# Block: stick-breaking attention, gated delta rule, memory cross-attention, product-key expert retrieval

A Trainium2 kernel in Tile, and a series of changes to it. Each change is traced through the code, then its result is given.

The kernel handles 1024 tokens in three groups of 256, 384 and 384, and for each group runs token mixing, cross attention over 256 memory columns and routing to experts. Projections on the TensorEngine use high and low float32r halves from `split`; ScalarE evaluates the exponentials and logarithms, VectorE most of the elementwise work. The delta rule is cut into chunks of 128 tokens whose `inverse` and `scan` are Python generators interleaved by `run`, even chunks using the `z` PSUM tiles and odd ones the `acc` tiles. Groups 0 and 1 gather expert rows by indirect DMA from indices kept in DRAM scratch, while the last group multiplies with all experts. Tracked tile dependencies and pool slots order the work; the page "SBUF — State Buffer" of the Trainium skill puts the usable SBUF at about 208 KiB per partition.

## The inputs

The reference program's inputs, by name, type and shape:

~~~text
x: float32 [1, 1024, 1024]
mem: float32 [1, 256, 1024]
g_mix: float32 [1, 1024]
w_in: float32 [1, 1024, 5640]
gdn_conv: float32 [1, 4, 1536]
gdn_a_log: float32 [1, 4]
gdn_dt_bias: float32 [1, 4]
gdn_norm_g: float32 [1, 128]
w_sb_up: float32 [1, 512, 1024]
w_gdn_up: float32 [1, 512, 1024]
w_mix_out: float32 [1, 1024, 1024]
g_cross: float32 [1, 1024]
g_mem: float32 [1, 1024]
w_cq: float32 [1, 1024, 1024]
w_ckv: float32 [1, 1024, 2048]
w_co: float32 [1, 1024, 1024]
g_peer: float32 [1, 1024]
w_pq: float32 [1, 1024, 2048]
peer_subkeys: float32 [1, 8, 2, 128, 128]
peer_u: float32 [1, 16384, 1024]
peer_v: float32 [1, 16384, 1024]
g_final: float32 [1024]
~~~

## The kernel

This version passes the check below.

~~~python
from contextlib import ExitStack
from itertools import chain as _chain
import concourse.bass as bass
import concourse.tile as tile
from concourse import mybir
from concourse._compat import with_exitstack
F32 = mybir.dt.float32
F32R = mybir.dt.float32r
BF = mybir.dt.bfloat16
I32 = mybir.dt.int32
U32 = mybir.dt.uint32
U16 = mybir.dt.uint16
AF = mybir.ActivationFunctionType
OP = mybir.AluOpType
AX = mybir.AxisListType
PSUM = bass.MemoryType.PSUM
DRAM = bass.MemoryType.DRAM
P = 128
D = 1024
SEQ = 1024
NMEM = 256
GROUPS = ((0, 256), (256, 384), (640, 384))
NDENSE = 1
TMAX = max(n for _, n in GROUPS)
KD = D // P
EPS = 1e-6
NSLOT = 128
NEG = -1e30
C_ID, C_SB, C_DEC, C_TRI, C_NONE, C_MEAN, C_ONE, C_HMEAN, C_CUM, C_PAIR, C_LT = range(11)
NCST = C_LT + 7
O_SB, O_G, O_Z, O_B, O_A, O_GS, O_GG = 0, 1536, 3072, 3584, 3588, 3592, 4616
@with_exitstack
def block_kernel(ctx: ExitStack, tc: tile.TileContext, x_t, mem_t, gains, cst, sel, eye, w_in, conv, a_log,
                 dt_bias, gdn_g, w_sb, w_gdn, w_mix, w_cq, w_ckv, w_co, w_pq, subk, peer_u, peer_v, peer_ut,
                 g_final, out):
    nc = tc.nc
    act, vec, pe, pool, sp = nc.scalar, nc.vector, nc.tensor, nc.gpsimd, nc.sync
    def open_pool(name, bufs=1, space=None, side=None, where=ctx):
        kw = {}
        if space is not None:
            kw["space"] = space
        if side is not None:
            kw["side"] = side
        return where.enter_context(tc.tile_pool(name=name, bufs=bufs, **kw))
    dram = open_pool("dram", space=DRAM)
    const = open_pool("const")
    wp = open_pool("wp", 2)
    gp = open_pool("gp", 1)
    pp = open_pool("pp", 2, PSUM)
    pz = open_pool("pz", 2, PSUM)
    pa = open_pool("pa", 2, PSUM)
    px = open_pool("px", 2, PSUM)
    def copy(o, i, scale=1.0):
        return act.activation(o, i, AF.Copy, scale=scale)
    def func(o, i, f, **kw):
        return act.activation(o, i, f, **kw)
    def stt(o, a, s, b, op0, op1):
        return vec.scalar_tensor_tensor(out=o, in0=a, scalar=s, in1=b, op0=op0, op1=op1)
    def split(hi, lo, src, scale=1.0):
        copy(hi, src, scale)
        if scale == 1.0:
            vec.tensor_sub(lo, src, hi)
        else:
            stt(lo, src, scale, hi, OP.mult, OP.subtract)
    def sigmoid(o, i):
        func(o, i, AF.Exp, scale=-1.0)
        func(o, o, AF.Ln, bias=1.0)
        func(o, o, AF.Exp, scale=-1.0)
    def rsqrt(o, i):
        func(o, i, AF.Ln, bias=epsc)
        func(o, o, AF.Exp, scale=-0.5)
    def acc_keep(o, lhsT, rhs, start):
        pe.matmul(o, lhsT=lhsT, rhs=rhs, start=start, stop=True, skip_group_check=True)
    def z_tile():
        return pz.tile([P, 512], F32, name="z")
    def a_tile():
        return pa.tile([P, 512], F32, name="acc")
    def j_tile():
        return pp.tile([P, 512], F32, name="pj")
    def by4(t):
        return t.rearrange("p (h t) -> p h t", h=4)
    def run(*its):
        its = list(its)
        while its:
            for it in list(its):
                if next(it, run) is run:
                    its.remove(it)
    cs = const.tile([P, NCST, P], F32, name="cs")
    sp.dma_start(cs, cst)
    ident = cs[:, C_ID]
    gn = const.tile([P, 4, KD], F32, name="gn")
    sp.dma_start(gn, gains)
    sl = const.tile([4, 4, P], F32, name="sl")
    sp.dma_start(sl, sel)
    cv = const.tile([P, 12, 4], F32, name="cv")
    sp.dma_start(cv, conv)
    gg = const.tile([P, 1], F32, name="gg")
    sp.dma_start(gg, gdn_g)
    ab = const.tile([4, 2], F32, name="ab")
    sp.dma_start(ab[:, 0:1], a_log)
    sp.dma_start(ab[:, 1:2], dt_bias)
    gf = const.tile([P, 512], F32, name="gf")
    for h in range(2):
        sp.dma_start(gf[64 * h:64 * h + 64], bass.AP(tensor=g_final.tensor, offset=g_final.offset + 512 * h,
                                                     ap=[[0, 64], [1, 512]]))
    ey = const.tile([P, 32, 32], F32, name="ey")
    sp.dma_start(ey.rearrange("p a b -> p (a b)"), bass.AP(tensor=eye.tensor, offset=eye.offset, ap=[[0, P], [1, 1024]]))
    epsc = const.tile([P, 1], F32, name="epsc")
    vec.memset(epsc, EPS)
    act.preload_act_table_set("natural_log_exp_and_others")
    neg_a = const.tile([4, 1], F32, name="neg_a")
    func(neg_a, ab[:, 0:1], AF.Exp)
    vec.tensor_scalar(neg_a, neg_a, -1.0, None, op0=OP.mult)
    idb = const.tile([P, P], BF, name="idb")
    vec.tensor_copy(idb, ident)
    mk = const.tile([P, 2, P], BF, name="mk")
    vec.tensor_copy(mk, cs[:, C_SB:C_SB + 2])
    trir = const.tile([P, 2, P], F32R, name="trir")
    vec.tensor_copy(trir, cs[:, C_TRI:C_TRI + 2])
    io16 = const.tile([P, 16], BF, name="io16")
    pool.iota(io16, pattern=[[1, 16]], base=0, channel_multiplier=0, allow_small_or_imprecise_dtypes=True)
    state = [const.tile([P, 4, P], F32, name=f"state{i}") for i in range(2)]
    vec.memset(state[0], 0.0)
    tail = const.tile([P, 12, 3], F32, name="tail")
    vec.memset(tail, 0.0)
    k_sc = dram.tile([P, 4, SEQ], F32, name="k_sc")
    v_sc = dram.tile([P, SEQ // P, 512], F32, name="v_sc")
    mk_sc = dram.tile([P, KD, NMEM], F32, name="mk_sc")
    mv_sc = dram.tile([P, 2, D], F32, name="mv_sc")
    gate_sc = dram.tile([len(GROUPS), 20, P, TMAX], F32, name="gate_sc")
    xn_sc = dram.tile([SEQ, D], F32, name="xn_sc")
    xr_sc = dram.tile([SEQ, D], F32, name="xr_sc")
    id_sc = dram.tile([SEQ, NSLOT], I32, name="id_sc")
    it_sc = dram.tile([SEQ // P, NSLOT, P], I32, name="it_sc")
    gt_sc = dram.tile([SEQ, NSLOT], F32, name="gt_sc")
    g_sc = dram.tile([P, P, TMAX], F32, name="g_sc")
    def norm_t(hi, lo, tmp, xs, gi, n, keep=None):
        ps = a_tile()[:, :n]
        for k in range(KD):
            sq = tmp.tile([P, n], F32, name="sq")
            func(sq, xs(k), AF.Square)
            pe.matmul(ps, lhsT=cs[:, C_MEAN], rhs=sq, start=k == 0, stop=k == KD - 1)
        rs = tmp.tile([P, n], F32, name="rs", bufs=1)
        rsqrt(rs, ps)
        for k in range(KD):
            y = tmp.tile([P, n], F32, name="sq") if keep is None else keep[:, k]
            stt(y, xs(k), gn[:, gi, k:k + 1], rs, OP.mult, OP.mult)
            split(hi[:, k], lo[:, k], y)
    def mm3(ps, wh, wl, hi, lo, kt):
        i = 0
        for k in range(kt):
            for a, b in ((wh, hi), (wl, hi), (wh, lo)):
                pe.matmul(ps, lhsT=a[:, k], rhs=b[:, k], start=i == 0, stop=i == 3 * kt - 1)
                i += 1
    def proj(w, col0, ncol, hi, lo, n, kt=KD):
        wv = w.rearrange("(k p) c -> p k c", p=P)
        for c in range(0, ncol, P):
            raw = wp.tile([P, KD, P], F32, name="raw", bufs=3)
            sp.dma_start(raw[:, :kt], wv[:, :, col0 + c:col0 + c + P])
            wh = wp.tile([P, KD, P], F32R, name="wh")
            wl = wp.tile([P, KD, P], F32R, name="wl")
            split(wh[:, :kt], wl[:, :kt], raw[:, :kt])
            ps = j_tile()[:, :n]
            mm3(ps, wh, wl, hi, lo, kt)
            yield c // P, ps
    def memory_kv():
        with ExitStack() as es:
            mp = open_pool("mp", 1, where=es)
            tmp = open_pool("mt", 2, where=es)
            mt = mp.tile([P, KD, NMEM], F32, name="mt")
            sp.dma_start(mt, mem_t.rearrange("(k p) m -> p k m", p=P))
            hi, lo = mp.tile([P, KD, NMEM], F32R, name="mhi"), mp.tile([P, KD, NMEM], F32R, name="mlo")
            norm_t(hi, lo, tmp, lambda k: mt[:, k], 2, NMEM)
            mv = mp.tile([P, 2, D], F32, name="mt")
            for i, ps in proj(w_ckv, 0, 2 * D, hi, lo, NMEM):
                e = tmp.tile([P, NMEM], F32, name="me")
                copy(e, ps)
                if i < KD:
                    sp.dma_start(mk_sc[:, i], e)
                else:
                    pt = z_tile()
                    for b in range(2):
                        pe.transpose(pt[:, b * P:(b + 1) * P], e[:, b * P:(b + 1) * P], ident)
                    vec.tensor_copy(mv[:, :, (i - KD) * P:(i - KD + 1) * P],
                                    pt[:, :2 * P].rearrange("p (b c) -> p b c", b=2))
            sp.dma_start(mv_sc, mv)
    xt_v = x_t.rearrange("(k p) t -> p k t", p=P)
    def stick(tmp, kT, vN, qT, sbo, e, qb, t0, on_act):
        r = slice(64 * e, 64 * e + 64)
        qs = slice(qb * P - t0, (qb + 1) * P - t0)
        car, oT_ = a_tile(), a_tile()
        for kb in range(qb, -1, -1):
            ks = slice(kb * P, (kb + 1) * P)
            z = z_tile()
            for h in range(4):
                acc_keep(z[:, h * P:(h + 1) * P], kT[r, h, ks], qT[r, h, qs], h == 0)
            if kb == qb:
                acc_keep(by4(z), idb, mk[:, 0, None, :].to_broadcast([P, 4, P]), False)
            l = tmp.tile([P, 512], F32, name="l")
            func(l, z, AF.Abs)
            func(l, l, AF.Exp, scale=-1.0)
            func(l, l, AF.Ln, bias=1.0)
            stt(l, z, 0.0, l, OP.max, OP.add)
            sh = tmp.tile([P, 512], F32R, name="sh")
            so = tmp.tile([P, 512], F32R, name="so")
            split(sh, so, l)
            for s in (sh, so):
                acc_keep(z, trir[:, 0], s, False)
            a = tmp.tile([P, 512], F32, name="a")
            if kb == qb:
                func(a, z, AF.Exp)
            else:
                (copy if on_act else vec.tensor_copy)(a, car)
                vec.tensor_add(a, z, a)
                func(a, a, AF.Exp)
            if kb:
                for s in (sh, so):
                    acc_keep(car, trir[:, 1], s, kb == qb and s is sh)
            for h in range(4):
                acc_keep(oT_[r, h * P:(h + 1) * P], vN[:, kb, h * P + 64 * e:h * P + 64 * e + 64],
                         a[:, h * P:(h + 1) * P], kb == qb and h == 0)
        copy(sbo[r, :, qs], by4(oT_[r]))
    class Chunk:
        def __init__(self, tmp, par, qc, kc, vc, bT, gT):
            self.tmp, self.par = tmp, par
            self.qc, self.kc, self.vc, self.bT, self.gT = qc, kc, vc, bT, gT
        def t4(self, name, own=False, bufs=1):
            return self.tmp.tile([P, 4, P], F32, name=f"{name}{self.par}" if own else name, bufs=bufs)
        def ps(self):
            return by4(a_tile() if self.par else z_tile())
        def prepare(self):
            tmp, bT, gT, kc, qc = self.tmp, self.bT, self.gT, self.kc, self.qc
            ps = self.ps()
            pe.matmul(ps[:, 0, 0:4], lhsT=bT, rhs=ident[:4, :4], start=True, stop=True)
            pe.matmul(ps[:, 0, 4:8], lhsT=gT, rhs=ident[:4, :4], start=True, stop=True)
            self.bg = bg = tmp.tile([P, 8], F32, name=f"bg{self.par}")
            vec.tensor_copy(bg, ps[:, 0, 0:8])
            ps = self.ps()
            pe.matmul(ps[:, 0, 0:4], lhsT=cs[:, C_CUM], rhs=bg[:, 4:8], start=True, stop=True)
            pe.matmul(ps[:4, 1], lhsT=bg[:, 4:8], rhs=cs[:, C_CUM], start=True, stop=True)
            ngc = tmp.tile([P, 4], F32, name="ngc")
            vec.tensor_scalar(ngc, ps[:, 0, 0:4], -1.0, None, op0=OP.mult)
            gcr = tmp.tile([4, P], F32, name="gcr")
            vec.tensor_copy(gcr, ps[:4, 1])
            yield
            row = self.ps()
            for h in range(4):
                acc_keep(row[:, h], sl[:, h], gcr, h == 0)
            eg = self.t4("eg", True)
            func(eg, row, AF.Exp)
            self.sc = sc = tmp.tile([P, 3, 4], F32, name=f"sc{self.par}")
            vec.tensor_add(sc[:, 1], row[:, :, P - 1], ngc)
            func(sc[:, 1], sc[:, 1], AF.Exp)
            func(sc[:, 0], ngc, AF.Exp, scale=-1.0)
            vec.tensor_mul(sc[:, 0], sc[:, 0], bg[:, 0:4])
            vec.tensor_copy(sc[:, 2], eg[:, :, P - 1])
            acc_keep(row, idb, mk[:, 1, None, :].to_broadcast([P, 4, P]), False)
            dT = self.t4("dT", True)
            for h in range(4):
                func(dT[:, h], row[:, h], AF.Exp, bias=ngc[:, h:h + 1])
            self.qd = self.t4("qd", True)
            vec.tensor_mul(self.qd, qc, eg)
            yield
            ps = self.ps()
            for h in range(4):
                pe.matmul(ps[:, h], lhsT=sl[:, h], rhs=bT, start=True, stop=True)
            kb = self.t4("kb", True)
            vec.tensor_mul(kb, kc, ps)
            pA = self.ps()
            for h in range(4):
                pe.matmul(pA[:, h], lhsT=kc[:, h], rhs=kb[:, h], start=True, stop=True)
            self.AT = self.t4("AT", True)
            stt(self.AT, pA, -1.0, dT, OP.mult, OP.mult)
            pQ = self.ps()
            for h in range(4):
                pe.matmul(pQ[:, h], lhsT=kc[:, h], rhs=qc[:, h], start=True, stop=True)
            self.QT = self.t4("QT", True)
            vec.tensor_mul(self.QT, pQ, dT)
            yield
        def level(self, l):
            b = self.t4("B", True, 2)
            pool.tensor_tensor(b, self.AT, (cs[:, C_LT + l, None, :]).to_broadcast([P, 4, P]), op=OP.mult)
            return b
        def inverse(self):
            yield from self.prepare()
            XT = self.t4("XT", True)
            vec.tensor_add(XT, self.level(0), ident[:, None, :].to_broadcast([P, 4, P]))
            nb = self.level(1)
            ps = self.ps()
            for h in range(4):
                pe.transpose(ps[:, h], XT[:, h], ident)
            X = self.t4("X", True)
            copy(X, ps)
            for l in range(1, 7):
                ps = self.ps()
                acc_keep(ps, idb, idb[:, None, :].to_broadcast([P, 4, P]), True)
                for h in range(4):
                    acc_keep(ps[:, h], nb[:, h], X[:, h], False)
                if l < 6:
                    nb = self.level(l + 1)
                J = self.t4("J", True)
                copy(J, ps)
                yield
                pT = self.ps()
                for h in range(4):
                    pe.matmul(pT[:, h], lhsT=J[:, h], rhs=XT[:, h], start=True, stop=True)
                if l < 6:
                    ps = self.ps()
                    for h in range(4):
                        pe.matmul(ps[:, h], lhsT=XT[:, h], rhs=J[:, h], start=True, stop=True)
                    X = self.t4("X", True)
                    copy(X, ps)
                XT = self.t4("XT", True)
                (copy if l % 2 else vec.tensor_copy)(XT, pT)
                yield
            self.XT = XT
        def scan(self, S, S2, o):
            XT, sc, bg = self.XT, self.sc, self.bg
            ps = self.ps()
            for h in range(4):
                pe.transpose(ps[:, h], self.vc[:, h], ident)
            vb = self.t4("vb")
            vec.tensor_mul(vb, ps, bg[:, 0:4, None].to_broadcast([P, 4, P]))
            ps = self.ps()
            for h in range(4):
                pe.transpose(ps[:, h], self.kc[:, h], ident)
            kbd, kd = self.t4("kb", True), self.t4("kd")
            vec.tensor_mul(kbd, ps, sc[:, 0, :, None].to_broadcast([P, 4, P]))
            vec.tensor_mul(kd, ps, sc[:, 1, :, None].to_broadcast([P, 4, P]))
            yield
            ps = self.ps()
            for h in range(4):
                pe.matmul(ps[:, h], lhsT=kbd[:, h], rhs=XT[:, h], start=True, stop=True)
            nw = self.t4("dT", True)
            copy(nw, ps, -1.0)
            yield
            ps = self.ps()
            for h in range(4):
                pe.matmul(ps[:, h], lhsT=XT[:, h], rhs=vb[:, h], start=True, stop=False)
                pe.matmul(ps[:, h], lhsT=nw[:, h], rhs=S[:, h], start=False, stop=True)
            vn = self.t4("eg", True)
            copy(vn, ps)
            yield
            ps = self.ps()
            for h in range(4):
                pe.matmul(ps[:, h], lhsT=kd[:, h], rhs=vn[:, h], start=True, stop=True)
            for h in range(4):
                stt(S2[:, h], S[:, h], sc[:, 2, h:h + 1], ps[:, h], OP.mult, OP.add)
            ps = self.ps()
            for h in range(4):
                pe.matmul(ps[:, h], lhsT=S[:, h], rhs=self.qd[:, h], start=True, stop=False)
                pe.matmul(ps[:, h], lhsT=vn[:, h], rhs=self.QT[:, h], start=False, stop=True)
            copy(o, ps)
            yield
    chunk_no = [0]
    def token_mixing(g, t0, T, x1_where):
        NB = T // P
        t1 = t0 + T
        last = t1 == SEQ
        with ExitStack() as eo:
            po = open_pool(f"po{g}", 1, where=eo)
            xh, xl = po.tile([P, KD, T], F32R, name="xhi"), po.tile([P, KD, T], F32R, name="xlo")
            sbo = po.tile([P, 4, T], F32, name="sbo")
            qkv = [po.tile([P, 4, T], F32, name=f"gc{i}") for i in range(3)]
            bT = po.tile([4, T], F32, name="bT")
            gT = po.tile([4, T], F32, name="gT")
            with ExitStack() as es:
                pn = open_pool(f"pn{g}", 1, where=es)
                tmp = open_pool(f"ta{g}", 2, where=es)
                for k in range(0, KD, 2):
                    sp.dma_start(qkv[k // 4][:, k % 4:k % 4 + 2], xt_v[:, k:k + 2, t0:t1])
                norm_t(xh, xl, tmp, lambda k: qkv[k // 4][:, k % 4], 0, T)
                kT = pn.tile([P, 4, t1], F32, name="kT")
                vN = pn.tile([P, t1 // P, 512], F32, name="vN")
                if g:
                    sp.dma_start(kT[:, :, :t0], k_sc[:, :, :t0])
                    sp.dma_start(vN[:, :t0 // P], v_sc[:, :t0 // P])
                qT = pn.tile([P, 4, T], F32, name="qT")
                for i, ps in proj(w_in, O_SB, 1536, xh, xl, T):
                    if i < 4:
                        copy(qT[:, i], ps, 0.125)
                    elif i < 8:
                        copy(kT[:, i - 4, t0:t1], ps)
                    else:
                        e = po.tile([P, T], F32, name="ev", bufs=2)
                        copy(e, ps)
                        pt = z_tile()
                        for b in range(NB):
                            pe.transpose(pt[:, b * P:(b + 1) * P], e[:, b * P:(b + 1) * P], ident)
                        copy(vN[:, t0 // P:t1 // P, (i - 8) * P:(i - 7) * P],
                             pt[:, :T].rearrange("p (b c) -> p b c", c=P))
                if not last:
                    sp.dma_start(k_sc[:, :, t0:t1], kT[:, :, t0:t1])
                    sp.dma_start(v_sc[:, t0 // P:t1 // P], vN[:, t0 // P:t1 // P])
                for qb in range(t0 // P, t1 // P):
                    for e in range(2):
                        stick(tmp, kT, vN, qT, sbo, e, qb, t0, g > 0)
                for i, ps in proj(w_in, O_G, 1536, xh, xl, T):
                    c = po.tile([P, T + 3], F32, name="ev", bufs=2)
                    copy(c[:, 3:], ps)
                    vec.tensor_copy(c[:, :3], tail[:, i])
                    vec.tensor_copy(tail[:, i], c[:, T:])
                    d = qkv[i // 4][:, i % 4]
                    copy(d, c[:, 0:T], cv[:, i, 0:1])
                    for j in range(1, 4):
                        stt(d, c[:, j:j + T], cv[:, i, j:j + 1], d, OP.mult, OP.add)
                raw = wp.tile([P, KD, P], F32, name="raw", bufs=3)
                vec.memset(raw, 0.0)
                wv = w_in.rearrange("(k p) c -> p k c", p=P)
                sp.dma_start(raw[:, :, 0:4], wv[:, :, O_B:O_B + 4])
                sp.dma_start(raw[:, :, 32:36], wv[:, :, O_A:O_A + 4])
                wh = wp.tile([P, KD, P], F32R, name="wh")
                wl = wp.tile([P, KD, P], F32R, name="wl")
                split(wh, wl, raw)
                ps = j_tile()[:, :T]
                mm3(ps, wh, wl, xh, xl, KD)
                sigmoid(bT, ps[0:4])
                ya = tmp.tile([4, T], F32, name="sq")
                yb = tmp.tile([4, T], F32, name="rs", bufs=1)
                func(ya, ps[32:36], AF.Identity, bias=ab[:, 1:2])
                func(yb, ya, AF.Abs)
                func(yb, yb, AF.Exp, scale=-1.0)
                func(yb, yb, AF.Ln, bias=1.0)
                stt(yb, ya, 0.0, yb, OP.max, OP.add)
                vec.tensor_scalar(gT, yb, neg_a, None, op0=OP.mult)
            oT = open_pool(f"pq{g}", 1, where=eo).tile([P, 4, T], F32, name="oT")
            with ExitStack() as es:
                tmp = open_pool(f"d2{g}", 2, where=es)
                for i in range(12):
                    d = qkv[i // 4][:, i % 4]
                    h = tmp.tile([P, T], F32, name="h")
                    sigmoid(h, d)
                    vec.tensor_mul(d, d, h)
                for i in range(8):
                    d = qkv[i // 4][:, i % 4]
                    h = tmp.tile([P, T], F32, name="h")
                    func(h, d, AF.Square)
                    ps = a_tile()[:, :T]
                    pe.matmul(ps, lhsT=cs[:, C_ONE], rhs=h, start=True, stop=True)
                    h = tmp.tile([P, T], F32, name="h")
                    rsqrt(h, ps)
                    stt(d, d, P ** -0.5 if i < 4 else 1.0, h, OP.mult, OP.mult)
                chunks, scans = [], []
                for c in range(NB):
                    cc = slice(c * P, (c + 1) * P)
                    ch = Chunk(tmp, c % 2, qkv[0][:, :, cc], qkv[1][:, :, cc], qkv[2][:, :, cc], bT[:, cc], gT[:, cc])
                    cur = chunk_no[0] % 2
                    chunk_no[0] += 1
                    chunks.append(ch)
                    scans.append((state[cur], state[1 - cur], oT[:, :, cc]))
                run(*[ch.inverse() for ch in chunks[:2]])
                run(chunks[0].scan(*scans[0]))
                run(chunks[1].scan(*scans[1]), *[ch.inverse() for ch in chunks[2:]])
                if NB > 2:
                    run(chunks[2].scan(*scans[2]))
                n = 0
                for o, m in ((O_Z, 512), (O_GS, 2048)):
                    for i, ps in proj(w_in, o, m, xh, xl, T):
                        e = po.tile([P, T], F32, name="ev", bufs=2)
                        sigmoid(e, ps)
                        if o == O_Z:
                            vec.tensor_mul(e, e, ps)
                        sp.dma_start(gate_sc[g, n, :, :T], e)
                        n += 1
            if g == 0:
                memory_kv()
            x1 = open_pool(f"x1{g}", 1, side="right", where=x1_where).tile([P, KD, T], F32, name="x1")
            with ExitStack() as es:
                p1 = open_pool(f"e1{g}", 1, where=es)
                tmp = open_pool(f"e2{g}", 2, where=es)
                sbh = po.tile([P, 4, T], F32R, name="gc0")
                sbl = po.tile([P, 4, T], F32R, name="gc1")
                for i in range(4):
                    split(sbh[:, i], sbl[:, i], sbo[:, i])
                oh = po.tile([P, 4, T], F32R, name="gc2")
                ol = p1.tile([P, 4, T], F32R, name="ol")
                for h in range(4):
                    q = tmp.tile([P, T], F32, name="h")
                    func(q, oT[:, h], AF.Square)
                    ps = a_tile()[:, :T]
                    pe.matmul(ps, lhsT=cs[:, C_HMEAN], rhs=q, start=True, stop=True)
                    q = tmp.tile([P, T], F32, name="h")
                    rsqrt(q, ps)
                    stt(oT[:, h], oT[:, h], gg, q, OP.mult, OP.mult)
                    zr = tmp.tile([P, T], F32, name="zr")
                    sp.dma_start(zr, gate_sc[g, h, :, :T])
                    vec.tensor_mul(q, oT[:, h], zr)
                    split(oh[:, h], ol[:, h], q)
                mh = po.tile([P, KD, T], F32R, name="xhi")
                ml = po.tile([P, KD, T], F32R, name="xlo")
                ws, wg = proj(w_sb, 0, D, sbh, sbl, T, 4), proj(w_gdn, 0, D, oh, ol, T, 4)
                for i in range(KD):
                    m = []
                    for b, it in enumerate((ws, wg)):
                        _, ps = next(it)
                        gr = tmp.tile([P, T], F32, name=f"gr{b}")
                        sp.dma_start(gr, gate_sc[g, 4 + 8 * b + i, :, :T])
                        vec.tensor_mul(gr, gr, ps)
                        m.append(gr)
                    vec.tensor_add(m[0], m[0], m[1])
                    split(mh[:, i], ml[:, i], m[0])
                for i, ps in proj(w_mix, 0, D, mh, ml, T):
                    xr = tmp.tile([P, T], F32, name="zr")
                    sp.dma_start(xr, xt_v[:, i, t0:t1])
                    vec.tensor_add(x1[:, i], ps, xr)
        return x1
    def cross(g, x1, T):
        NB = T // P
        with ExitStack() as es:
            p1 = open_pool(f"c1{g}", 1, where=es)
            tmp = open_pool(f"c2{g}", 2, where=es)
            mK = p1.tile([P, KD, NMEM], F32, name="mK")
            sp.dma_start(mK, mk_sc)
            mV = p1.tile([P, 2, D], F32, name="mV")
            sp.dma_start(mV, mv_sc)
            hi, lo = p1.tile([P, KD, T], F32R, name="xhi"), p1.tile([P, KD, T], F32R, name="xlo")
            norm_t(hi, lo, tmp, lambda k: x1[:, k], 1, T)
            qT = p1.tile([P, KD, T], F32, name="qT")
            for i, ps in proj(w_cq, 0, D, hi, lo, T):
                copy(qT[:, i], ps, 1.0 / 16)
            oh, ol = p1.tile([P, KD, T], F32R, name="xhi"), p1.tile([P, KD, T], F32R, name="xlo")
            for h in range(4):
                pT = tmp.tile([P, 2, T], F32, name="pT")
                for b in range(NB):
                    bs = slice(b * P, (b + 1) * P)
                    s = z_tile()[:, :NMEM]
                    for k in range(2):
                        pe.matmul(s, lhsT=qT[:, 2 * h + k, bs], rhs=mK[:, 2 * h + k], start=k == 0, stop=k == 1)
                    mx = tmp.tile([P, 2], F32, name="mx")
                    vec.tensor_reduce(mx[:, 0:1], s, op=OP.max, axis=AX.X)
                    vec.tensor_scalar(mx[:, 0:1], mx[:, 0:1], -1.0, None, op0=OP.mult)
                    p = tmp.tile([P, NMEM], F32, name="p")
                    func(p, s, AF.Exp, bias=mx[:, 0:1], accum_out=mx[:, 1:2])
                    vec.reciprocal(mx[:, 1:2], mx[:, 1:2])
                    vec.tensor_scalar(p, p, mx[:, 1:2], None, op0=OP.mult)
                    tp = a_tile().rearrange("p (m t) -> p m t", m=4)[:, :2]
                    for m in range(2):
                        pe.transpose(tp[:, m], p[:, m * P:(m + 1) * P], ident)
                    copy(pT[:, :, bs], tp)
                for d in range(2):
                    ps = j_tile()[:, :T]
                    for m in range(2):
                        pe.matmul(ps, lhsT=mV[:, m, (2 * h + d) * P:(2 * h + d + 1) * P], rhs=pT[:, m],
                                  start=m == 0, stop=m == 1)
                    split(oh[:, 2 * h + d], ol[:, 2 * h + d], ps)
            for i, ps in proj(w_co, 0, D, oh, ol, T):
                vec.tensor_add(x1[:, i], ps, x1[:, i])
    def routing(g, x1, t0, T, dense=None):
        NB = T // P
        with ExitStack() as es:
            p1 = open_pool(f"r1{g}", 1, where=es)
            tmp = open_pool(f"r2{g}", 2, where=es)
            sk = p1.tile([P, 16, P], F32, name="sk")
            sp.dma_start(sk, subk)
            if dense:
                xn = None
                hi, lo, acc, sel3 = dense
            else:
                xn = p1.tile([P, KD, T], F32, name="xn")
                hi, lo = p1.tile([P, KD, T], F32R, name="xhi"), p1.tile([P, KD, T], F32R, name="xlo")
            norm_t(hi, lo, tmp, lambda k: x1[:, k], 3, T, keep=xn)
            tv = p1.tile([P, NB, 16, 16], F32, name="tv")
            ti = p1.tile([P, NB, 16, 16], U32, name="ti")
            for i, ps in proj(w_pq, 0, 2048, hi, lo, T):
                q = tmp.tile([P, T], F32, name="q")
                copy(q, ps)
                s = a_tile()[:, :T].rearrange("p (b n) -> p b n", n=P)
                for b in range(NB):
                    pe.matmul(s[:, b], lhsT=q[:, b * P:(b + 1) * P], rhs=sk[:, i], start=True, stop=True)
                s0 = tmp.tile([P, NB, P], F32, name="s0")
                copy(s0, s)
                s1 = tmp.tile([P, NB, P], F32, name="s1")
                for b in range(NB):
                    vec.max(tv[:, b, i, 0:8], s0[:, b])
                for b in range(NB):
                    vec.match_replace(s1[:, b], tv[:, b, i, 0:8], s0[:, b], -3.0e38)
                for b in range(NB):
                    vec.max_index(ti[:, b, i, 0:8], tv[:, b, i, 0:8], s0[:, b])
                for b in range(NB):
                    vec.max(tv[:, b, i, 8:16], s1[:, b])
                for b in range(NB):
                    vec.max_index(ti[:, b, i, 8:16], tv[:, b, i, 8:16], s1[:, b])
            for b in range(NB):
                gt, ex = choose(tmp, tv[:, b], ti[:, b])
                if dense:
                    for w, src in enumerate((ex[:, 0], ex[:, 1], gt)):
                        tp = z_tile()
                        pe.transpose(tp[:, :P], src.rearrange("p h a -> p (h a)"), ident)
                        copy(sel3[:, w, b * P:(b + 1) * P], tp[:, :P])
                else:
                    store_choice(tmp, gt, ex, t0 // P + b)
            for src, dst in ((xn, xn_sc), (x1, xr_sc)):
                if src is None:
                    continue
                for b in range(NB):
                    e = acc[:, b] if dense else tmp.tile([P, D], F32, name="tr", bufs=1)
                    for hh in range(2):
                        tp = z_tile()
                        for k in range(4):
                            pe.transpose(tp[:, k * P:(k + 1) * P], src[:, 4 * hh + k, b * P:(b + 1) * P], ident)
                        copy(e[:, hh * 512:(hh + 1) * 512], tp)
                    if not dense:
                        sp.dma_start(dst[t0 + b * P:t0 + (b + 1) * P], e)
    def choose(tmp, tv, ti):
        pick = lambda t, w: t.rearrange("p (h s) a -> p h s a", s=2)[:, :, w]
        v0, v1 = pick(tv, 0), pick(tv, 1)
        iff = tmp.tile([P, 16, 16], BF, name="iff")
        vec.tensor_copy(iff, ti)
        cd = tmp.tile([P, 8, 112], F32, name="cd", bufs=1)
        vec.tensor_add(cd[:, :, :64].rearrange("p h (a b) -> p h a b", b=16),
                       v0[:, :, 0:4, None].to_broadcast([P, 8, 4, 16]), v1[:, :, None, :].to_broadcast([P, 8, 4, 16]))
        vec.tensor_add(cd[:, :, 64:].rearrange("p h (a b) -> p h a b", b=4),
                       v0[:, :, 4:16, None].to_broadcast([P, 8, 12, 4]),
                       v1[:, :, None, 0:4].to_broadcast([P, 8, 12, 4]))
        ce = tmp.tile([P, 8, 112], F32, name="ce", bufs=1)
        bs = tmp.tile([P, 8, 16], F32, name="bs")
        bp = tmp.tile([P, 8, 16], U32, name="bp")
        for h in range(8):
            vec.max(bs[:, h, 0:8], cd[:, h])
        for h in range(8):
            vec.match_replace(ce[:, h], bs[:, h, 0:8], cd[:, h], -3.0e38)
        for h in range(8):
            vec.max_index(bp[:, h, 0:8], bs[:, h, 0:8], cd[:, h])
        for h in range(8):
            vec.max(bs[:, h, 8:16], ce[:, h])
        for h in range(8):
            vec.max_index(bp[:, h, 8:16], bs[:, h, 8:16], ce[:, h])
        gt = tmp.tile([P, 8, 16], F32, name="gt")
        vec.tensor_sub(gt, bs, bs[:, :, 0:1].to_broadcast([P, 8, 16]))
        func(gt, gt, AF.Exp)
        sm = tmp.tile([P, 8], F32, name="sm")
        vec.tensor_reduce(sm, gt, op=OP.add, axis=AX.X)
        vec.reciprocal(sm, sm)
        vec.tensor_mul(gt, gt, sm[:, :, None].to_broadcast([P, 8, 16]))
        pi = tmp.tile([P, 8, 16], I32, name="pi")
        vec.tensor_copy(pi, bp)
        ra = tmp.tile([P, 2, 8, 16], I32, name="ra")
        rb = tmp.tile([P, 2, 8, 16], I32, name="rb")
        vec.tensor_single_scalar(ra[:, 0], pi, 4, op=OP.arith_shift_right)
        vec.tensor_single_scalar(ra[:, 1], pi, 2, op=OP.arith_shift_right)
        vec.tensor_single_scalar(rb[:, 0], pi, 15, op=OP.bitwise_and)
        vec.tensor_single_scalar(rb[:, 1], pi, 3, op=OP.bitwise_and)
        fa = tmp.tile([P, 2, 8, 16], BF, name="fa")
        fb = tmp.tile([P, 2, 8, 16], BF, name="fb")
        vec.tensor_copy(fa, ra)
        vec.tensor_copy(fb, rb)
        vec.tensor_scalar(fa[:, 1], fa[:, 1], -12.0, None, op0=OP.add)
        lm = tmp.tile([P, 8, 16], U16, name="lm")
        vec.tensor_single_scalar(lm, pi, 64, op=OP.is_ge)
        vec.copy_predicated(fa[:, 0], lm, fa[:, 1])
        vec.copy_predicated(fb[:, 0], lm, fb[:, 1])
        ex = tmp.tile([P, 2, 8, 16], F32, name="ex")
        for w, f in enumerate((fa, fb)):
            one = tmp.tile([P, 8, 16, 16], BF, name="one")
            vec.tensor_tensor(one, f[:, 0, :, :, None].to_broadcast([P, 8, 16, 16]),
                              io16[:, None, None, :].to_broadcast([P, 8, 16, 16]), op=OP.is_equal)
            vec.tensor_mul(one, one, pick(iff, w)[:, :, None, :].to_broadcast([P, 8, 16, 16]))
            vec.tensor_reduce(ex[:, w], one, op=OP.add, axis=AX.X)
        return gt, ex
    def store_choice(tmp, gt, ex, blk):
        rows = slice(blk * P, (blk + 1) * P)
        sp.dma_start(gt_sc[rows], gt.rearrange("p h a -> p (h a)"))
        ef = tmp.tile([P, NSLOT], F32, name="ef")
        stt(ef.rearrange("p (h a) -> p h a", h=8), ex[:, 0], 128.0, ex[:, 1], OP.mult, OP.add)
        eid = tmp.tile([P, 2, NSLOT], I32, name="eid")
        vec.tensor_copy(eid[:, 0], ef)
        sp.dma_start(id_sc[rows], eid[:, 0])
        tp = z_tile()
        pe.transpose(tp[:, :P], ef, ident)
        vec.tensor_copy(eid[:, 1], tp[:, :P])
        sp.dma_start(it_sc[blk], eid[:, 1])
    def fetch(src, index):
        t = gp.tile([P, D], F32, name="row", bufs=5)
        pool.indirect_dma_start(out=t, out_offset=None, in_=src,
                                in_offset=bass.IndirectOffsetOnAxis(ap=index, axis=0))
        return t
    def retrieve_u(blk, keep):
        rows = slice(blk * P, (blk + 1) * P)
        ix = gp.tile([P, NSLOT], I32, name="ix", bufs=2)
        sp.dma_start(ix, id_sc[rows])
        gt = gp.tile([P, NSLOT], F32, name="ggt", bufs=2)
        sp.dma_start(gt, gt_sc[rows])
        xs = gp.tile([P, D], F32, name="xs")
        sp.dma_start(xs, xn_sc[rows])
        hh = gp.tile([P, NSLOT], F32, name="hh", bufs=2)
        scr = gp.tile([P, D], BF, name="scr")
        for j in range(NSLOT):
            t = fetch(peer_u, ix[:, j:j + 1])
            vec.tensor_tensor_reduce(out=scr, in0=t, in1=xs, scale=1.0, scalar=0.0, op0=OP.mult, op1=OP.add,
                                     accum_out=hh[:, j:j + 1])
            yield
        func(hh, hh, AF.Gelu)
        tc.keep_in_program_order(act.preload_act_table_set("natural_log_exp_and_others"))
        vec.tensor_mul(hh, hh, gt)
        tp = px.tile([P, 512], F32, name="ac")
        pe.transpose(tp[:, :P], hh, ident)
        ht = gp.tile([P, P], F32, name="ht", bufs=2)
        copy(ht, tp[:, :P])
        keep.append(ht)
    def retrieve_v(blk, keep):
        ht = keep[0]
        it = gp.tile([P, P], I32, name="it", bufs=2)
        sp.dma_start(it, it_sc[blk])
        for q in range(2):
            ac = px.tile([P, 512], F32, name="ac")
            for w in range(2):
                c0 = 64 * q + 32 * w
                sb = gp.tile([P, 32, 32], F32, name="sb")
                vec.tensor_mul(sb, ey, ht[:, c0:c0 + 32, None].to_broadcast([P, 32, 32]))
                for j in range(32):
                    t = fetch(peer_v, it[:, c0 + j:c0 + j + 1])
                    for d in range(2):
                        pe.matmul(ac[64 * d + 32 * w:64 * d + 32 * w + 32], lhsT=sb[:, j], rhs=t[:, 512 * d:512 * d + 512],
                                  start=j == 0, stop=j == 31)
                    yield
            r0 = blk * P + 64 * q
            xr = gp.tile([P, 512], F32, name="xr")
            y = gp.tile([P, 512], F32, name="y")
            for d in range(2):
                sp.dma_start(xr[64 * d:64 * d + 64], xr_sc[r0:r0 + 64, 512 * d:512 * d + 512])
            vec.tensor_add(y, ac, xr)
            finish(y, xr, ac, r0)
    def finish(y, scr, ps, r0):
        fs = gp.tile([P, 2], F32, name="fs", bufs=2)
        func(scr, y, AF.Square, accum_out=fs[:, 0:1])
        pe.matmul(ps[:, 0:1], lhsT=cs[:, C_PAIR], rhs=fs[:, 0:1], start=True, stop=True)
        rsqrt(fs[:, 1:2], ps[:, 0:1])
        stt(y, y, fs[:, 1:2], gf, OP.mult, OP.mult)
        for d in range(2):
            sp.dma_start(out[r0:r0 + 64, 512 * d:512 * d + 512], y[64 * d:64 * d + 64])
    def spread_gates(g, sel3, T):
        with ExitStack() as es:
            tmp = open_pool(f"g{g}", 2, where=es)
            io = tmp.tile([P, P], F32, name="io", bufs=1)
            pool.iota(io, pattern=[[1, P]], base=0, channel_multiplier=0, allow_small_or_imprecise_dtypes=True)
            for c0 in range(0, T, 64):
                st = tmp.tile([P, P, 64], F32, name="st")
                for c in range(c0, c0 + 64, 4):
                    ps = by4(a_tile())
                    for j in range(4):
                        o0 = tmp.tile([P, P], F32, name="o0", bufs=4)
                        o1 = tmp.tile([P, P], F32, name="o1", bufs=4)
                        t = c + j
                        vec.tensor_scalar(o0, io, sel3[:, 0, t:t + 1], sel3[:, 2, t:t + 1], op0=OP.is_equal, op1=OP.mult)
                        vec.tensor_scalar(o1, io, sel3[:, 1, t:t + 1], None, op0=OP.is_equal)
                        pe.matmul(ps[:, j], lhsT=o1, rhs=o0, start=True, stop=True)
                    copy(st[:, :, c - c0:c - c0 + 4], ps.rearrange("p j r -> p r j"))
                for r in range(0, P, 32):
                    sp.dma_start(g_sc[r:r + 32, :, c0:c0 + 64].rearrange("r p t -> p r t"), st[:, r:r + 32])
    def retrieve_dense(g, xh, xl, acc, t0, T):
        NB = T // P
        RG = 4
        with ExitStack() as es:
            tmp = open_pool(f"h{g}", 2, where=es)
            ut_v = peer_ut.rearrange("(k p) e -> p k e", p=P)
            for r0 in range(0, P, RG):
                part = []
                for r in range(r0, r0 + RG):
                    raw = wp.tile([P, KD, P], F32, name="raw", bufs=3)
                    sp.dma_start(raw, ut_v[:, :, r * P:(r + 1) * P])
                    uh = wp.tile([P, KD, P], F32R, name="wh")
                    ul = wp.tile([P, KD, P], F32R, name="wl")
                    split(uh, ul, raw)
                    vr = tmp.tile([P, D], F32, name="vr")
                    sp.dma_start(vr, peer_v[r * P:(r + 1) * P])
                    vh = tmp.tile([P, D], F32R, name="vh", bufs=RG + 1)
                    vl = tmp.tile([P, D], F32R, name="vl", bufs=RG + 1)
                    split(vh, vl, vr)
                    gm = tmp.tile([P, T], F32, name="gm")
                    sp.dma_start(gm, g_sc[r, :, :T])
                    ps = j_tile()[:, :T]
                    mm3(ps, uh, ul, xh, xl, KD)
                    h = tmp.tile([P, T], F32, name="h")
                    func(h, ps, AF.Gelu)
                    vec.tensor_mul(h, h, gm)
                    ah = tmp.tile([P, T], F32R, name="ah", bufs=RG + 1)
                    al = tmp.tile([P, T], F32R, name="al", bufs=RG + 1)
                    split(ah, al, h)
                    part.append((ah, al, vh, vl))
                for b in range(NB):
                    for d in range(2):
                        ps = z_tile()
                        i, bs, dd = 0, slice(b * P, (b + 1) * P), slice(512 * d, 512 * d + 512)
                        for ah, al, vh, vl in part:
                            for a, v in ((ah, vh), (al, vh), (ah, vl)):
                                pe.matmul(ps, lhsT=a[:, bs], rhs=v[:, dd], start=i == 0, stop=i == 3 * RG - 1)
                                i += 1
                        vec.tensor_add(acc[:, b, dd], ps, acc[:, b, dd])
            gfull = gp.tile([P, D], F32, name="row", bufs=5)
            sp.dma_start(gfull, bass.AP(tensor=g_final.tensor, offset=g_final.offset, ap=[[0, P], [1, D]]))
            act.preload_act_table_set("natural_log_exp_and_others")
            for b in range(NB):
                fs = tmp.tile([P, 2], F32, name="fs")
                scr = gp.tile([P, D], F32, name="row", bufs=5)
                func(scr, acc[:, b], AF.Square, scale=D ** -0.5, accum_out=fs[:, 0:1])
                rsqrt(fs[:, 1:2], fs[:, 0:1])
                o = gp.tile([P, D], F32, name="row", bufs=5)
                stt(o, acc[:, b], fs[:, 1:2], gfull, OP.mult, OP.mult)
                sp.dma_start(out[t0 + b * P:t0 + (b + 1) * P], o)
    def retrieve(t0, T):
        pending = None
        for blk in range(t0 // P, (t0 + T) // P):
            keep = []
            its = [retrieve_u(blk, keep)]
            if pending:
                its.append(retrieve_v(*pending))
            run(*its)
            pending = (blk, keep)
        run(retrieve_v(*pending))
    for g, (t0, T) in enumerate(GROUPS):
        with ExitStack() as ed:
            with ExitStack() as ex:
                x1 = token_mixing(g, t0, T, ex)
                cross(g, x1, T)
                dense = None
                if g >= len(GROUPS) - NDENSE:
                    pd = open_pool(f"pd{g}", 1, where=ed)
                    dense = (pd.tile([P, KD, T], F32R, name="xh"), pd.tile([P, KD, T], F32R, name="xl"),
                             pd.tile([P, T // P, D], F32, name="acc"), pd.tile([P, 3, T], F32, name="sel3"))
                routing(g, x1, t0, T, dense)
            if g:
                retrieve(*GROUPS[g - 1])
            if dense:
                spread_gates(g, dense[3], T)
                retrieve_dense(g, *dense[:3], t0, T)
def _constants(np):
    i = np.arange(P)
    r, c = i[:, None], i[None, :]
    m = np.zeros((NCST, P, P), np.float32)
    m[C_ID] = r == c
    m[C_SB] = np.where(r >= c, NEG, 0.0)
    m[C_DEC] = np.where(c >= r, 0.0, NEG)
    m[C_TRI] = np.where(r >= c, -1.0, 0.0)
    m[C_NONE] = -1.0
    m[C_MEAN] = 1.0 / D
    m[C_ONE] = 1.0
    m[C_HMEAN] = 1.0 / P
    m[C_CUM] = r <= c
    m[C_PAIR] = np.where(r % 64 == c % 64, 1.0 / D, 0.0)
    for l in range(7):
        b = 1 << l
        m[C_LT + l] = ((c // b) % 2 == 1) & (r // b == c // b - 1)
    sel = np.zeros((4, 4, P), np.float32)
    for h in range(4):
        sel[h, h] = 1.0
    return np.ascontiguousarray(m.transpose(1, 0, 2)), sel, np.eye(32, dtype=np.float32).reshape(1, 32 * 32)
def _arrays(inputs):
    import numpy as np
    a = {n: np.asarray(v) for n, v in inputs.items()}
    cst, sel, eye = _constants(np)
    fold = lambda v: v.reshape(KD, P).T
    lay = dict(
        x_t=a["x"][0].T, mem_t=a["mem"][0].T,
        gains=np.stack([fold(a[n][0]) for n in ("g_mix", "g_cross", "g_mem", "g_peer")], axis=1),
        cst=cst, sel=sel, eye=eye, w_in=a["w_in"][0],
        conv=a["gdn_conv"][0].reshape(4, 12, P).transpose(2, 1, 0),
        a_log=a["gdn_a_log"][0].reshape(4, 1), dt_bias=a["gdn_dt_bias"][0].reshape(4, 1),
        gdn_g=a["gdn_norm_g"][0].reshape(P, 1),
        w_sb=a["w_sb_up"][0], w_gdn=a["w_gdn_up"][0], w_mix=a["w_mix_out"][0], w_cq=a["w_cq"][0],
        w_ckv=a["w_ckv"][0], w_co=a["w_co"][0], w_pq=a["w_pq"][0],
        subk=a["peer_subkeys"][0].reshape(16, P, P).transpose(2, 0, 1),
        peer_u=a["peer_u"][0], peer_v=a["peer_v"][0], peer_ut=a["peer_u"][0].T, g_final=a["g_final"])
    return {n: np.ascontiguousarray(v) for n, v in lay.items()}
def kernel(**inputs):
    import concourse.bacc as _bacc
    import concourse.tile as _tile
    from concourse.bass_utils import run_bass_kernel_spmd as _run
    nc = _bacc.Bacc("TRN2", target_bir_lowering=False, num_devices=1)
    arrays, args = {}, {}
    for name, v in _arrays(inputs).items():
        arrays[f"in_{name}_dram"] = v
        args[name] = nc.dram_tensor(f"in_{name}_dram", v.shape, mybir.dt.from_np(v.dtype), kind="ExternalInput").ap()
    args["out"] = nc.dram_tensor("out_0_dram", (SEQ, D), F32, kind="ExternalOutput").ap()
    with _tile.TileContext(nc, schedule_with_timeline_sim=True) as tc:
        block_kernel(tc, **args)
    r = _run(nc, [arrays], core_ids=[0])
    return r.results[0]["out_0_dram"].reshape(1, SEQ, D)
~~~

## The check

Each version is built for the chip and then run in the instruction-level simulator with its race detector on. The run must end, and the outputs must be finite and agree with the reference within bounds. A version can fail by a data race (a PSUM bank conflict among them), a semaphore race, a deadlock, NaN or inf, wrong values, a read of memory that it has not written, or a refusal by the build. The simulator fills memory that was never written with NaN and refuses most reads of bytes that still belong to an earlier tile. Tile gives a tile its slot at its first write; tiles of one tag take their slots in the order in which the code first writes them, while other ready work may be reordered; a deadlock over slots is found when the kernel is built.

## Change 1, to the kernel above

~~~diff
--- before.py
+++ after.py
@@ -246,7 +246,7 @@
             row = self.ps()
             for h in range(4):
                 acc_keep(row[:, h], sl[:, h], gcr, h == 0)
-            eg = self.t4("eg", True)
+            eg = self.t4("eg")
             func(eg, row, AF.Exp)
             self.sc = sc = tmp.tile([P, 3, 4], F32, name=f"sc{self.par}")
             vec.tensor_add(sc[:, 1], row[:, :, P - 1], ngc)
@@ -255,7 +255,7 @@
             vec.tensor_mul(sc[:, 0], sc[:, 0], bg[:, 0:4])
             vec.tensor_copy(sc[:, 2], eg[:, :, P - 1])
             acc_keep(row, idb, mk[:, 1, None, :].to_broadcast([P, 4, P]), False)
-            dT = self.t4("dT", True)
+            dT = self.t4("dT")
             for h in range(4):
                 func(dT[:, h], row[:, h], AF.Exp, bias=ngc[:, h:h + 1])
             self.qd = self.t4("qd", True)
@@ -264,7 +264,7 @@
             ps = self.ps()
             for h in range(4):
                 pe.matmul(ps[:, h], lhsT=sl[:, h], rhs=bT, start=True, stop=True)
-            kb = self.t4("kb", True)
+            kb = self.t4("kb")
             vec.tensor_mul(kb, kc, ps)
             pA = self.ps()
             for h in range(4):
@@ -324,21 +324,21 @@
             ps = self.ps()
             for h in range(4):
                 pe.transpose(ps[:, h], self.kc[:, h], ident)
-            kbd, kd = self.t4("kb", True), self.t4("kd")
+            kbd, kd = self.t4("kb"), self.t4("kd")
             vec.tensor_mul(kbd, ps, sc[:, 0, :, None].to_broadcast([P, 4, P]))
             vec.tensor_mul(kd, ps, sc[:, 1, :, None].to_broadcast([P, 4, P]))
             yield
             ps = self.ps()
             for h in range(4):
                 pe.matmul(ps[:, h], lhsT=kbd[:, h], rhs=XT[:, h], start=True, stop=True)
-            nw = self.t4("dT", True)
+            nw = self.t4("dT")
             copy(nw, ps, -1.0)
             yield
             ps = self.ps()
             for h in range(4):
                 pe.matmul(ps[:, h], lhsT=XT[:, h], rhs=vb[:, h], start=True, stop=False)
                 pe.matmul(ps[:, h], lhsT=nw[:, h], rhs=S[:, h], start=False, stop=True)
-            vn = self.t4("eg", True)
+            vn = self.t4("eg")
             copy(vn, ps)
             yield
             ps = self.ps()
@@ -818,11 +818,11 @@
                     dense = (pd.tile([P, KD, T], F32R, name="xh"), pd.tile([P, KD, T], F32R, name="xl"),
                              pd.tile([P, T // P, D], F32, name="acc"), pd.tile([P, 3, T], F32, name="sel3"))
                 routing(g, x1, t0, T, dense)
-            if g:
-                retrieve(*GROUPS[g - 1])
             if dense:
                 spread_gates(g, dense[3], T)
                 retrieve_dense(g, *dense[:3], t0, T)
+        if not dense:
+            retrieve(t0, T)
 def _constants(np):
     i = np.arange(P)
     r, c = i[:, None], i[None, :]
~~~

The change gives the tiles eg, dT and kb one tag each for both chunk parities, and calls retrieve for each non-dense group at the end of its own iteration. Two things are to be checked: whether each single-buffer holder of eg, dT and kb can be released without waiting on a later holder, and whether retrieve runs exactly once per non-dense group, after routing has written its DRAM scratch.

`run` emits one segment of each chunk per round. Chunk 0's `eg` is last read by `vec.tensor_mul(self.qd, qc, eg)`, before its yield. Its `dT` is read after the yield, where `self.AT` and `self.QT` are written, while chunk 1's `dT` waits. Those lines use chunk 0's own tags, `z` slots and the first holder of `kb`; chunk 1 works in `acc`. So chunk 0 frees `dT` and `kb`.

Beside chunk 2's inverse, chunk 1's scan goes first in each round. Its `nw` precedes chunk 2's `dT`, and the matmuls that read `nw` need no later holder. Chunk 2's `eg` precedes `vn` and is freed by writing `self.qd`, into a slot whose readers are in chunk 0's finished scan. Chunk 2's `kb` follows `kbd`, whose matmuls precede `nw`. The scans of chunks 0 and 2 run alone, so no holder waits on a later one.

`dense` is `None` for groups 0 and 1 and a tuple for group 2, so `retrieve(t0, T)` runs once for rows 0-255 and once for 256-639. It follows `routing`, and its loads depend on the stores to the scratch tiles.

Verdict: it passes the check.

Result: the version passed the check.

## Change 2, on top of change 1

~~~diff
--- before.py
+++ after.py
@@ -448,11 +448,13 @@
                     chunk_no[0] += 1
                     chunks.append(ch)
                     scans.append((state[cur], state[1 - cur], oT[:, :, cc]))
-                run(*[ch.inverse() for ch in chunks[:2]])
-                run(chunks[0].scan(*scans[0]))
-                run(chunks[1].scan(*scans[1]), *[ch.inverse() for ch in chunks[2:]])
-                if NB > 2:
-                    run(chunks[2].scan(*scans[2]))
+                for c in range(0, NB, 2):
+                    its = [ch.inverse() for ch in chunks[c:c + 2]]
+                    if c:
+                        its.append(_chain.from_iterable(chunks[i].scan(*scans[i]) for i in (c - 2, c - 1)))
+                    run(*its)
+                for i in range((NB - 1) // 2 * 2, NB):
+                    run(chunks[i].scan(*scans[i]))
                 n = 0
                 for o, m in ((O_Z, 512), (O_GS, 2048)):
                     for i, ps in proj(w_in, o, m, xh, xl, T):
@@ -462,8 +464,8 @@
                             vec.tensor_mul(e, e, ps)
                         sp.dma_start(gate_sc[g, n, :, :T], e)
                         n += 1
-            if g == 0:
-                memory_kv()
+                if g == 0:
+                    memory_kv()
             x1 = open_pool(f"x1{g}", 1, side="right", where=x1_where).tile([P, KD, T], F32, name="x1")
             with ExitStack() as es:
                 p1 = open_pool(f"e1{g}", 1, where=es)
~~~

The change runs the scans of chunks 0 and 1, chained, beside the inverse of chunk 2, and calls memory_kv while the d2 pool is open. Two things are to be checked: whether memory_kv's pools fit in SBUF beside the d2 pool, and whether the single-buffer tags shared by chunk 2's inverse and chunk 0's scan, such as dT, eg, qd0 and QT0, are released without a circular wait.

`memory_kv` opens `mp` with three 8 KiB tags and `mt` with 5 KiB while group 0's `d2` is open. The version it starts from holds 21 `t4` buffers of 2 KiB in `d2`, 45.4 KiB with the small tiles. Adding `const` 23, `wp` 28, `gp` 39, `po` 36 and `pq` 4 gives about 204.5 of 208 KiB, so the pools fit.

In group 1 `NB` is 3, and each round of `run` emits chunk 2's inverse before chunk 0's scan. In round two chunk 2 writes `dT`, then the scan's `nw` asks for the same single slot. Chunk 2's `dT` is released only after `vec.tensor_mul(self.QT, pQ, dT)`, which needs the one `QT0` slot. Chunk 0 holds that slot until its scan's last segment reads `rhs=self.QT[:, h]` with `lhsT=vn[:, h]`, and `vn` is copied from matmuls that read `nw`.

So `nw` waits on `dT`, `dT` on `QT0`, `QT0` on `vn`, `vn` on `nw`. A second circle, through `eg` and `qd0`, is not reached, since `vn` is never ready to write. The build deadlocks.

Verdict: it deadlocks.

Result: the version deadlocked.

~~~text
DeadlockException: Deadlock detected!
Tile gc0_12044 (needed by I-12046, InstActivation from kernel.py::54) is waiting for a slot of tag 'gc0' (without tag= or offset=, a tile's tag is its name) of pool 'po1' (bufs=1); all of that tag's slots are held by gc0_8785.
Tile vb_11097 (needed by I-11098, InstTensorTensor from kernel.py::323) is waiting for a slot of tag 'vb' (without tag= or offset=, a tile's tag is its name) of pool 'd21' (bufs=1); all of that tag's slots are held by vb_10965.
Tile qd0_10995 (needed by I-10996, InstTensorTensor from kernel.py::262) is waiting for a slot of tag 'qd0' (without tag= or offset=, a tile's tag is its name) of pool 'd21' (bufs=1); all of that tag's slots are held by qd0_10587.
[cut]
~~~

## Change 3, to the kernel above

~~~diff
--- before.py
+++ after.py
@@ -612,7 +612,7 @@
         vec.tensor_add(cd[:, :, 64:].rearrange("p h (a b) -> p h a b", b=4),
                        v0[:, :, 4:16, None].to_broadcast([P, 8, 12, 4]),
                        v1[:, :, None, 0:4].to_broadcast([P, 8, 12, 4]))
-        ce = tmp.tile([P, 8, 112], F32, name="ce", bufs=1)
+        ce = tmp.tile([P, 8, 112], F32, name="ce")
         bs = tmp.tile([P, 8, 16], F32, name="bs")
         bp = tmp.tile([P, 8, 16], U32, name="bp")
         for h in range(8):
@@ -683,10 +683,9 @@
         xs = gp.tile([P, D], F32, name="xs")
         sp.dma_start(xs, xn_sc[rows])
         hh = gp.tile([P, NSLOT], F32, name="hh", bufs=2)
-        scr = gp.tile([P, D], BF, name="scr")
         for j in range(NSLOT):
             t = fetch(peer_u, ix[:, j:j + 1])
-            vec.tensor_tensor_reduce(out=scr, in0=t, in1=xs, scale=1.0, scalar=0.0, op0=OP.mult, op1=OP.add,
+            vec.tensor_tensor_reduce(out=t, in0=t, in1=xs, scale=1.0, scalar=0.0, op0=OP.mult, op1=OP.add,
                                      accum_out=hh[:, j:j + 1])
             yield
         func(hh, hh, AF.Gelu)
~~~

The change gives ce the two buffers of its pool's default, and drops scr so that tensor_tensor_reduce in retrieve_u writes its products over the fetched row t. Two things are to be checked: whether the second ce buffer fits in SBUF at the peak of routing, and whether t may be both in0 and out, with nothing reading the fetched row afterwards.

`ce` is `[P, 8, 112]` in F32, 3.5 KiB per partition, and `r2` defaults to two buffers, so routing grows by 3.5 KiB while `gp` loses the 2 KiB of `scr`. Group 1 is the peak: `const` 23, `wp` 28, `gp` 37, `x1` 12, `r1` 50 and `r2` 52.6 KiB, about 203 of 208 KiB. Group 2 trades `xn`, `xhi` and `xlo` in `r1` for 40.5 KiB of `pd`, drops `ef`, `eid` and `tr`, and stays near 200 KiB. Both fit.

`fetch` makes a new `row` tile for every `j`; `peer_u` itself is never written. The reduce is the only instruction that reads `t`, and `out` and `in0` have the same access pattern. The Trainium skill, "DVE: scalar operands, raw-bit mode, write accounting and state across instructions", says that the program is applied per element, so each product lands on an element already read. Only `accum_out`, column `j` of `hh`, is used later. With five `row` slots, a later gather into this slot waits until the reduce has released `t`.

Verdict: it passes the check.

Result: the version passed the check.

## Change 4, to the kernel above

~~~diff
--- before.py
+++ after.py
@@ -818,11 +818,11 @@
                     dense = (pd.tile([P, KD, T], F32R, name="xh"), pd.tile([P, KD, T], F32R, name="xl"),
                              pd.tile([P, T // P, D], F32, name="acc"), pd.tile([P, 3, T], F32, name="sel3"))
                 routing(g, x1, t0, T, dense)
-            if g:
-                retrieve(*GROUPS[g - 1])
             if dense:
                 spread_gates(g, dense[3], T)
                 retrieve_dense(g, *dense[:3], t0, T)
+        if not dense:
+            retrieve(t0, T)
 def _constants(np):
     i = np.arange(P)
     r, c = i[:, None], i[None, :]
~~~

The change calls retrieve for a non-dense group at the end of that group's own iteration, instead of after the next group's routing. Two things are to be checked: whether each non-dense group is retrieved exactly once, after routing has written its id_sc, it_sc, gt_sc, xn_sc and xr_sc rows, and whether Gelu in retrieve_u and the next group's Exp and Ln each run with their own activation table set.

`GROUPS` has three entries, and `g >= len(GROUPS) - NDENSE` holds only for group 2. `dense` is reset to `None` in each iteration, so `if not dense` is true for groups 0 and 1 and false for group 2's tuple. `retrieve(t0, T)` covers blocks 0-1 and then 2-4, each once, and `retrieve_dense` writes `out` from row 640. The call stands after both `with` blocks, so it follows `routing` of its group. The five scratch tensors are tiles of the `dram` pool, so each load depends on the store of its rows. `retrieve` opens no pool; its tiles come from `gp` and `px`.

`func(hh, hh, AF.Gelu)` is followed by a preload of `"natural_log_exp_and_others"` under `tc.keep_in_program_order`. The Trainium skill, "ScalarE: Activation LUTs", places exp and ln together in that set and gelu in another, and says that the compiler back end puts a load before every activation that needs one. The next group's `AF.Exp` and `AF.Ln` may fall between two Gelus; that costs table loads and leaves the values unchanged.

Verdict: it passes the check.

Result: the version passed the check.
